# S5 stage: lag-block matmuls, their staging buffer and the stores to the kernel table moved from one partition quadrant to four

A Trainium2 kernel in raw Bass, reviewed for correctness before it was run.

## The reference

~~~python
import math
import jax
import jax.numpy as jnp
from jax import lax
import numpy as np
D_MODEL = 1024
BATCH = 1
SEQ = 128
DEPTH = 1
DEC_BATCH = 1
DEC_SEQ = 1024
PAST_LEN = 128
GRID_W = 64
GLA_HEADS = 4
GLA_KEY = D_MODEL // 2
GLA_VAL = D_MODEL
GLA_DK = GLA_KEY // GLA_HEADS
GLA_DV = GLA_VAL // GLA_HEADS
GATE_RANK = 16
GLA_TAU = 16.0
GLA_CHUNK = 64
S5_WIDTH = D_MODEL
S5_GROUP = 16
S5_GROUPS = S5_WIDTH // S5_GROUP
S5_STATE = 64
S5_CHUNK = 128
LRU_WIDTH = 3 * D_MODEL // 2
LRU_BLOCK = 128
LRU_BLOCKS = LRU_WIDTH // LRU_BLOCK
LRU_CONV = 4
LRU_C = 8.0
MLP_HIDDEN = 4 * D_MODEL
ALPHA = (2.0 * DEPTH) ** 0.25
BETA = (8.0 * DEPTH) ** -0.25
IN_WIDTHS = (GLA_KEY, GLA_KEY, GLA_VAL, GLA_VAL, 2 * GATE_RANK, S5_WIDTH, LRU_WIDTH, LRU_WIDTH, 3 * D_MODEL)
IN_COLS = sum(IN_WIDTHS)
kernel_name = "hybrid_gla_s5_rglru_flow_step"
F32 = jnp.float32
def _flip(z):
    return jnp.flip(z, axis=1)
def _in_splits():
    return tuple(int(i) for i in np.cumsum(IN_WIDTHS)[:-1])
def layer_norm(x, g, b, eps=1e-5):
    xf = x.astype(F32)
    mu = jnp.mean(xf, axis=-1, keepdims=True)
    var = jnp.mean(jnp.square(xf - mu), axis=-1, keepdims=True)
    y = (xf - mu) * lax.rsqrt(var + eps)
    return (y * g.astype(F32) + b.astype(F32)).astype(x.dtype)
def grid_pos_embed(n_tokens, dim):
    rows = n_tokens // GRID_W
    quarter = dim // 4
    omega = 1.0 / (10000.0 ** (jnp.arange(quarter, dtype=F32) / quarter))
    r = jnp.arange(rows, dtype=F32)[:, None, None] * omega
    cl = jnp.arange(GRID_W, dtype=F32)[None, :, None] * omega
    shape = (rows, GRID_W, quarter)
    emb = jnp.concatenate([jnp.broadcast_to(jnp.sin(r), shape), jnp.broadcast_to(jnp.cos(r), shape),
                           jnp.broadcast_to(jnp.sin(cl), shape), jnp.broadcast_to(jnp.cos(cl), shape)], axis=-1)
    return emb.reshape(rows * GRID_W, dim)
def gla_scan(q, k, v, log_a, s0):
    bsz, T, H, DK = q.shape
    DV = v.shape[-1]
    n = T // GLA_CHUNK
    def chunks(z):
        return z.reshape(bsz, n, GLA_CHUNK, H, z.shape[-1])
    q, k, v, log_a = chunks(q), chunks(k), chunks(v), chunks(log_a)
    cum = jnp.cumsum(log_a, axis=2)
    last = cum[:, :, -1:]
    q_dec = q * jnp.exp(cum)
    k_inv = k * jnp.exp(-cum)
    k_end = k * jnp.exp(last - cum)
    mask = jnp.tril(jnp.ones((GLA_CHUNK, GLA_CHUNK), dtype=bool))
    scores = jnp.where(mask, jnp.einsum("bnthk,bnshk->bnhts", q_dec, k_inv), 0.0)
    o_intra = jnp.einsum("bnhts,bnshv->bnthv", scores, v)
    upd = jnp.einsum("bnshk,bnshv->nbhkv", k_end, v)
    decay = jnp.exp(jnp.moveaxis(last[:, :, 0], 1, 0))
    def step(S, inp):
        d, u = inp
        return d[..., None] * S + u, S
    s_fin, s_start = lax.scan(step, s0, (decay, upd))
    o_inter = jnp.einsum("bnthk,nbhkv->bnthv", q_dec, s_start)
    return (o_intra + o_inter).reshape(bsz, T, H, DV), s_fin
def _complex_combine(e1, e2):
    a1r, a1i, b1r, b1i = e1
    a2r, a2i, b2r, b2i = e2
    return (a2r * a1r - a2i * a1i, a2r * a1i + a2i * a1r,
            a2r * b1r - a2i * b1i + b2r, a2r * b1i + a2i * b1r + b2i)
def _real_combine(e1, e2):
    return (e1[0] * e2[0], e2[0] * e1[1] + e2[1])
def s5_scan(u, lam_re, lam_im, log_step, b_re, b_im, c_re, c_im, s_re0, s_im0):
    bsz, T, G, I = u.shape
    n = T // S5_CHUNK
    step = jnp.exp(log_step)[:, None]
    mag = jnp.exp(lam_re * step)
    ang = lam_im * step
    ab_re, ab_im = mag * jnp.cos(ang), mag * jnp.sin(ang)
    den = jnp.square(lam_re) + jnp.square(lam_im)
    nr = ab_re - 1.0
    f_re = (nr * lam_re + ab_im * lam_im) / den
    f_im = (ab_im * lam_re - nr * lam_im) / den
    bb_re = f_re[..., None] * b_re - f_im[..., None] * b_im
    bb_im = f_re[..., None] * b_im + f_im[..., None] * b_re
    u_chunks = jnp.moveaxis(u.reshape(bsz, n, S5_CHUNK, G, I), 1, 0)
    def chunk_step(carry, u_c):
        s_re, s_im = carry
        x_re = jnp.einsum("bcgi,gpi->bcgp", u_c, bb_re)
        x_im = jnp.einsum("bcgi,gpi->bcgp", u_c, bb_im)
        x_re = x_re.at[:, 0].add(ab_re * s_re - ab_im * s_im)
        x_im = x_im.at[:, 0].add(ab_re * s_im + ab_im * s_re)
        a_re = jnp.broadcast_to(ab_re, x_re.shape)
        a_im = jnp.broadcast_to(ab_im, x_im.shape)
        _, _, h_re, h_im = lax.associative_scan(_complex_combine, (a_re, a_im, x_re, x_im), axis=1)
        y = jnp.einsum("bcgp,gip->bcgi", h_re, c_re) - jnp.einsum("bcgp,gip->bcgi", h_im, c_im)
        return (h_re[:, -1], h_im[:, -1]), y
    (s_re, s_im), ys = lax.scan(chunk_step, (s_re0, s_im0), u_chunks)
    return jnp.moveaxis(ys, 0, 1).reshape(bsz, T, G, I), s_re, s_im
def rglru_scan(x, gate_a, gate_i, lam, h0):
    log_a = -LRU_C * jax.nn.softplus(-lam) * jax.nn.sigmoid(gate_a)
    a = jnp.exp(log_a)
    b = jnp.sqrt(-jnp.expm1(2.0 * log_a)) * (jax.nn.sigmoid(gate_i) * x)
    b = b.at[:, 0].add(a[:, 0] * h0)
    _, h = lax.associative_scan(_real_combine, (a, b), axis=1)
    return h, h[:, -1]
def centred_depthwise_conv(x, w, bias):
    T = x.shape[1]
    left = LRU_CONV // 2
    right = LRU_CONV - 1 - left
    xp = jnp.pad(x, ((0, 0), (left, right), (0, 0)))
    return bias + sum(w[j] * xp[:, j:j + T] for j in range(LRU_CONV))
def mixer(h, lw, init):
    gla0, s5re0, s5im0, lru0 = [s.astype(F32) for s in init]
    bsz, T, _ = h.shape
    dt = h.dtype
    proj = h @ lw["w_in"]
    q, k, v, r, glr, u, lx, ly, gates = jnp.split(proj, _in_splits(), axis=-1)
    qh = q.astype(F32).reshape(bsz, T, GLA_HEADS, GLA_DK) * (GLA_DK ** -0.5)
    kh = k.astype(F32).reshape(bsz, T, GLA_HEADS, GLA_DK)
    vh = v.astype(F32).reshape(bsz, T, GLA_HEADS, GLA_DV)
    logits = jnp.einsum("bter,erk->btek", glr.astype(F32).reshape(bsz, T, 2, GATE_RANK),
                        lw["gla_w_gate"].astype(F32)) + lw["gla_b_gate"].astype(F32)
    log_a = (jax.nn.log_sigmoid(logits) / GLA_TAU).reshape(bsz, T, 2, GLA_HEADS, GLA_DK)
    o_f, sg_f = gla_scan(qh, kh, vh, log_a[:, :, 0], gla0[:, 0])
    o_b, sg_b = gla_scan(_flip(qh), _flip(kh), _flip(vh), _flip(log_a[:, :, 1]), gla0[:, 1])
    o = o_f + _flip(o_b)
    mu = jnp.mean(o, axis=-1, keepdims=True)
    var = jnp.mean(jnp.square(o - mu), axis=-1, keepdims=True)
    on = ((o - mu) * lax.rsqrt(var + 1e-5)).reshape(bsz, T, GLA_VAL)
    y_gla = (on * lw["gla_norm_g"].astype(F32) * jax.nn.silu(r.astype(F32))).astype(dt)
    uf = u.astype(F32)
    ug = uf.reshape(bsz, T, S5_GROUPS, S5_GROUP)
    s5p = [lw[nm].astype(F32) for nm in ("s5_b_re", "s5_b_im", "s5_c_re", "s5_c_im")]
    lam_re = lw["s5_lam_re"].astype(F32)
    lam_im = lw["s5_lam_im"].astype(F32)
    log_step = lw["s5_log_step"].astype(F32)
    ys_f, sr_f, si_f = s5_scan(ug, lam_re[0], lam_im[0], log_step[0], *s5p, s5re0[:, 0], s5im0[:, 0])
    ys_b, sr_b, si_b = s5_scan(_flip(ug), lam_re[1], lam_im[1], log_step[1], *s5p, s5re0[:, 1], s5im0[:, 1])
    ys = (ys_f + _flip(ys_b)).reshape(bsz, T, S5_WIDTH) + lw["s5_d"].astype(F32) * uf
    ys = jax.nn.gelu(ys).astype(dt)
    y_s5 = ys * jax.nn.sigmoid(ys @ lw["s5_w_glu"])
    xc = centred_depthwise_conv(lx, lw["lru_conv_w"], lw["lru_conv_b"]).astype(F32)
    xb = xc.reshape(bsz, T, LRU_BLOCKS, LRU_BLOCK)
    ga = jnp.einsum("btnc,encd->btend", xb, lw["lru_w_a"].astype(F32)).reshape(bsz, T, 2, LRU_WIDTH) \
        + lw["lru_b_a"].astype(F32)
    gi = jnp.einsum("btnc,encd->btend", xb, lw["lru_w_i"].astype(F32)).reshape(bsz, T, 2, LRU_WIDTH) \
        + lw["lru_b_i"].astype(F32)
    lam = lw["lru_lam"].astype(F32)
    hf, lf = rglru_scan(xc, ga[:, :, 0], gi[:, :, 0], lam[0], lru0[:, 0])
    hb, lb = rglru_scan(_flip(xc), _flip(ga[:, :, 1]), _flip(gi[:, :, 1]), lam[1], lru0[:, 1])
    y_lru = ((hf + _flip(hb)) * jax.nn.gelu(ly.astype(F32))).astype(dt)
    g_gla, g_s5, g_lru = jnp.split(jax.nn.sigmoid(gates), 3, axis=-1)
    merged = (g_gla * (y_gla @ lw["w_br_gla"]) + g_s5 * (y_s5 @ lw["w_br_s5"])
              + g_lru * (y_lru @ lw["w_br_lru"]))
    out = merged @ lw["w_out"]
    finals = (jnp.stack([sg_f, sg_b], axis=1), jnp.stack([sr_f, sr_b], axis=1),
              jnp.stack([si_f, si_b], axis=1), jnp.stack([lf, lb], axis=1))
    return out, finals
def trunk_layer(x, mod, lw, init):
    shift1, scale1, gate1, shift2, scale2, gate2 = jnp.split(mod[:, None, :], 6, axis=-1)
    mix, finals = mixer(x * (1 + scale1) + shift1, lw, init)
    x = layer_norm(ALPHA * x + gate1 * mix, lw["ln1_g"], lw["ln1_b"])
    hid = jnp.square(jax.nn.relu((x * (1 + scale2) + shift2) @ lw["w_mlp_in"]))
    x = layer_norm(ALPHA * x + gate2 * (hid @ lw["w_mlp_out"]), lw["ln2_g"], lw["ln2_b"])
    return x, finals
def setup_inputs(seed: int = 0) -> dict:
    key = jax.random.key(seed)
    ks = iter(jax.random.split(key, 64))
    L, D = DEPTH, D_MODEL
    def nrm(shape, scale):
        return scale * jax.random.normal(next(ks), shape, F32)
    def unif(shape, lo, hi):
        return jax.random.uniform(next(ks), shape, F32, lo, hi)
    lru_a8 = unif((L, 2, LRU_WIDTH), 0.9, 0.999)
    lru_s = lru_a8 ** (1.0 / LRU_C)
    inp = {}
    inp["x_prompt"] = nrm((BATCH, SEQ, D), 1.0)
    inp["x_sample"] = nrm((DEC_BATCH, DEC_SEQ, D), 1.0)
    inp["state_gla"] = nrm((DEC_BATCH, L, 2, GLA_HEADS, GLA_DK, GLA_DV), 1.0)
    inp["state_s5_re"] = nrm((DEC_BATCH, L, 2, S5_GROUPS, S5_STATE), 0.1)
    inp["state_s5_im"] = nrm((DEC_BATCH, L, 2, S5_GROUPS, S5_STATE), 0.1)
    inp["state_lru"] = nrm((DEC_BATCH, L, 2, LRU_WIDTH), 0.5)
    inp["c"] = nrm((DEC_BATCH, D), 1.0)
    inp["c_ctx"] = nrm((D,), 1.0)
    inp["w_ada"] = nrm((L, D, 6 * D), 0.5 * D ** -0.5)
    inp["b_ada"] = nrm((L, 6 * D), 0.02)
    inp["w_in"] = nrm((L, D, IN_COLS), D ** -0.5)
    inp["gla_w_gate"] = nrm((L, 2, GATE_RANK, GLA_KEY), GATE_RANK ** -0.5)
    inp["gla_b_gate"] = nrm((L, 2, GLA_KEY), 0.1)
    inp["gla_norm_g"] = 1.0 + nrm((L, GLA_VAL), 0.02)
    inp["s5_lam_re"] = -0.5 + nrm((L, 2, S5_GROUPS, S5_STATE), 0.01)
    inp["s5_lam_im"] = jnp.pi * jnp.arange(S5_STATE, dtype=F32) + nrm((L, 2, S5_GROUPS, S5_STATE), 0.01)
    inp["s5_log_step"] = unif((L, 2, S5_GROUPS), math.log(0.001), math.log(0.1))
    inp["s5_b_re"] = nrm((L, S5_GROUPS, S5_STATE, S5_GROUP), (2 * S5_GROUP) ** -0.5)
    inp["s5_b_im"] = nrm((L, S5_GROUPS, S5_STATE, S5_GROUP), (2 * S5_GROUP) ** -0.5)
    inp["s5_c_re"] = nrm((L, S5_GROUPS, S5_GROUP, S5_STATE), S5_STATE ** -0.5)
    inp["s5_c_im"] = nrm((L, S5_GROUPS, S5_GROUP, S5_STATE), S5_STATE ** -0.5)
    inp["s5_d"] = nrm((L, S5_WIDTH), 1.0)
    inp["s5_w_glu"] = nrm((L, S5_WIDTH, S5_WIDTH), S5_WIDTH ** -0.5)
    inp["lru_conv_w"] = nrm((L, LRU_CONV, LRU_WIDTH), LRU_CONV ** -0.5)
    inp["lru_conv_b"] = nrm((L, LRU_WIDTH), 0.02)
    inp["lru_w_a"] = nrm((L, 2, LRU_BLOCKS, LRU_BLOCK, LRU_BLOCK), LRU_BLOCK ** -0.5)
    inp["lru_b_a"] = nrm((L, 2, LRU_WIDTH), 0.1)
    inp["lru_w_i"] = nrm((L, 2, LRU_BLOCKS, LRU_BLOCK, LRU_BLOCK), LRU_BLOCK ** -0.5)
    inp["lru_b_i"] = nrm((L, 2, LRU_WIDTH), 0.1)
    inp["lru_lam"] = jnp.log(lru_s) - jnp.log1p(-lru_s)
    inp["w_br_gla"] = nrm((L, GLA_VAL, D), GLA_VAL ** -0.5)
    inp["w_br_s5"] = nrm((L, S5_WIDTH, D), S5_WIDTH ** -0.5)
    inp["w_br_lru"] = nrm((L, LRU_WIDTH, D), LRU_WIDTH ** -0.5)
    inp["w_out"] = nrm((L, D, D), BETA * D ** -0.5)
    inp["ln1_g"] = 1.0 + nrm((L, D), 0.02)
    inp["ln1_b"] = nrm((L, D), 0.02)
    inp["ln2_g"] = 1.0 + nrm((L, D), 0.02)
    inp["ln2_b"] = nrm((L, D), 0.02)
    inp["w_mlp_in"] = nrm((L, D, MLP_HIDDEN), D ** -0.5)
    inp["w_mlp_out"] = nrm((L, MLP_HIDDEN, D), BETA * MLP_HIDDEN ** -0.5)
    return inp
def reference(x_prompt, x_sample, state_gla, state_s5_re, state_s5_im, state_lru, c, c_ctx,
              w_ada, b_ada, w_in, gla_w_gate, gla_b_gate, gla_norm_g,
              s5_lam_re, s5_lam_im, s5_log_step, s5_b_re, s5_b_im, s5_c_re, s5_c_im, s5_d, s5_w_glu,
              lru_conv_w, lru_conv_b, lru_w_a, lru_b_a, lru_w_i, lru_b_i, lru_lam,
              w_br_gla, w_br_s5, w_br_lru, w_out, ln1_g, ln1_b, ln2_g, ln2_b, w_mlp_in, w_mlp_out):
    bp = x_prompt.shape[0]
    xp = x_prompt
    xs = x_sample + grid_pos_embed(x_sample.shape[1], D_MODEL).astype(x_sample.dtype)
    silu_ctx = jax.nn.silu(c_ctx)[None]
    silu_c = jax.nn.silu(c)
    zero_init = (jnp.zeros((bp, 2, GLA_HEADS, GLA_DK, GLA_DV), F32),
                 jnp.zeros((bp, 2, S5_GROUPS, S5_STATE), F32),
                 jnp.zeros((bp, 2, S5_GROUPS, S5_STATE), F32),
                 jnp.zeros((bp, 2, LRU_WIDTH), F32))
    fin_gla, fin_s5_re, fin_s5_im, fin_lru = [], [], [], []
    for l in range(DEPTH):
        lw = {"w_in": w_in[l], "gla_w_gate": gla_w_gate[l], "gla_b_gate": gla_b_gate[l],
              "gla_norm_g": gla_norm_g[l], "s5_lam_re": s5_lam_re[l], "s5_lam_im": s5_lam_im[l],
              "s5_log_step": s5_log_step[l], "s5_b_re": s5_b_re[l], "s5_b_im": s5_b_im[l],
              "s5_c_re": s5_c_re[l], "s5_c_im": s5_c_im[l], "s5_d": s5_d[l], "s5_w_glu": s5_w_glu[l],
              "lru_conv_w": lru_conv_w[l], "lru_conv_b": lru_conv_b[l], "lru_w_a": lru_w_a[l],
              "lru_b_a": lru_b_a[l], "lru_w_i": lru_w_i[l], "lru_b_i": lru_b_i[l], "lru_lam": lru_lam[l],
              "w_br_gla": w_br_gla[l], "w_br_s5": w_br_s5[l], "w_br_lru": w_br_lru[l], "w_out": w_out[l],
              "ln1_g": ln1_g[l], "ln1_b": ln1_b[l], "ln2_g": ln2_g[l], "ln2_b": ln2_b[l],
              "w_mlp_in": w_mlp_in[l], "w_mlp_out": w_mlp_out[l]}
        mod_ctx = silu_ctx @ w_ada[l] + b_ada[l]
        xp, fin = trunk_layer(xp, mod_ctx, lw, zero_init)
        fin_gla.append(fin[0])
        fin_s5_re.append(fin[1])
        fin_s5_im.append(fin[2])
        fin_lru.append(fin[3])
        mod_lat = silu_c @ w_ada[l] + b_ada[l]
        cache_l = (state_gla[:, l], state_s5_re[:, l], state_s5_im[:, l], state_lru[:, l])
        xs, _ = trunk_layer(xs, mod_lat, lw, cache_l)
    sdt = x_prompt.dtype
    new_state_gla = jnp.stack(fin_gla, axis=1).astype(sdt)
    new_state_s5_re = jnp.stack(fin_s5_re, axis=1).astype(sdt)
    new_state_s5_im = jnp.stack(fin_s5_im, axis=1).astype(sdt)
    new_state_lru = jnp.stack(fin_lru, axis=1).astype(sdt)
    return (xp, xs, new_state_gla, new_state_s5_re, new_state_s5_im, new_state_lru)
_drawn_inputs = setup_inputs
def setup_inputs(seed=0):
    import zlib
    import numpy as np
    out = dict(_drawn_inputs(seed))
    spreads = {}
    factors = {'state_gla': 8.0,
     'state_s5_re': 41.122,
     'state_s5_im': 42.036,
     'state_lru': 17.913,
     'gla_norm_g': 159.267,
     's5_lam_re': 80.13,
     's5_c_re': 38.1,
     's5_c_im': 37.474,
     's5_w_glu': 21.71,
     'lru_b_a': 3.789,
     'ln1_g': 7.841,
     'ln1_b': 7.992,
     'ln2_g': 7.175,
     'ln2_b': 19.53,
     's5_d': 4.206,
     'w_br_s5': 2.811}
    for name, (base, spread) in spreads.items():
        noise = np.random.default_rng([zlib.crc32(name.encode()), seed]).standard_normal(out[name].shape)
        drawn = base * np.exp(spread * noise) if base else spread * noise
        out[name] = jnp.asarray(drawn.astype(out[name].dtype))
    for name, factor in factors.items():
        out[name] = (out[name] * factor).astype(out[name].dtype)
    return out
~~~

## The kernel before

This version passed the check below.

Parts that the change does not touch are left out, as marked.

~~~python
from contextlib import ExitStack
import numpy as np
import concourse.bass as bass
from concourse import mybir
F32 = mybir.dt.float32
F32R = mybir.dt.float32r
I32 = mybir.dt.int32
ALU = mybir.AluOpType
ACT = mybir.ActivationFunctionType
P = 128
D = 1024
KD = D // P
TC = 128
TS = 1024
T = TC + TS
NB = 3
BW = T // NB
GRID_W = 64
ROWS = TS // GRID_W
ALPHA = 2.0 ** 0.25
LN_EPS = 1e-5
HEADS = 4
DK = 128
DV = 256
RANK = 16
GLA_TAU = 16.0
GCH = 64
NPAIR = T // P
LBLK = 12
CONV = 4
LRU_C = 8.0
NMOD1 = 2 * KD
NROW = KD - 1
LXW = T + 6
LXC = 2
LXS = TC + 5
XCW = LXW - CONV + 1
XCS = LXS - LXC
GROUPS = 64
S5P = 64
S5I = 16
SCH = 8
NCH = T // SCH
NCC = TC // SCH
NCS = TS // SCH
HID = 4 * D
HG = 4
NHG = HID // P // HG
UW = 1024
PROJ0 = 7
AHEAD = 3
AHEAD_BANK = (0, 1, 5, 6, 7, 2, 3, 4, 0)
GATE_BANK = (0, 1, 5)
AHEAD_UNITS = 5
U_AHEAD = 3
U_BANK = (0, 1, 2)
PAD_SLACK = 32
(PC_W, PC_B, PC_BA, PC_BI, PC_C, PC_H0, PC_NEG, PC_NEG2) = (0, 4, 5, 7, 9, 11, 13, 15)
NPC = 17
# ... lines 60 to 80 left out
class Early:
    COLS = 4 * T + HEADS * DK + 4 * HEADS + NPAIR + T // 2 + 2 * UW
    def __init__(self, nc, ctx):
        def sb(name, shape, dt=F32):
            return ctx.enter_context(nc.sbuf_tensor(name, shape, dt))
# ... lines 86 to 92 left out
class Core:
    def __init__(self, nc, ctx, dram):
        self.nc, self.ctx, self.dram = nc, ctx, dram
        self.zero = ctx.enter_context(nc.sbuf_tensor("zero", [P, 1], F32))[:, 0:1]
        self.psum = ctx.enter_context(nc.psum_tensor("bank", [P, 8 * 512], F32))
        self.bank = [self.psum[:, i * 512:(i + 1) * 512] for i in range(8)]
        self.stage, self.sems = 1, []
    def weight_buffers(self, ctx):
        self.raw, self.hi, self.lo = ([ctx.enter_context(self.nc.sbuf_tensor(f"w{self.stage}_{part}{s}", [P, UW], dt)) for s in range(2)]
                                      for part, dt in (("raw", F32), ("hi", F32R), ("lo", F32R)))
    def sem(self, name):
        self.sems.append(self.nc.alloc_semaphore(name=f"stage{self.stage}_{name}"))
# ... lines 105 to 168 left out
def modulate_and_lru(core, hhi, hlo, mod, lctx, gctx):
    nc, dram = core.nc, core.dram
    with ExitStack() as ctx:
        ctx.callback(core.end_stage)
        def sb(name, shape, dt=F32):
            return ctx.enter_context(nc.sbuf_tensor(name, shape, dt))
        def sem(name):
            return core.sem(name)
        NSR, NSC = 4, 5
        S = Stream(core, "lru")
        with ExitStack() as early:
            def tmp_sb(name, shape):
                return early.enter_context(nc.sbuf_tensor(name, shape, F32))
# ... lines 182 to 190 left out
        s5_lam = lctx.enter_context(nc.sbuf_tensor("lam", [P, 3, GROUPS], F32))
# ... lines 192 to 234 left out
        GN = 4 * NB
        NEXT = 2 * LBLK
        NCOL = NMOD1 - NROW
# ... lines 238 to 678 left out
def gla(core, hhi, hlo, pre, lam):
    nc, dram = core.nc, core.dram
    with ExitStack() as ctx:
        ctx.callback(core.end_stage)
        def sb(name, shape, dt=F32):
            return ctx.enter_context(nc.sbuf_tensor(name, shape, dt))
        def sem(name):
            return core.sem(name)
        S = Stream(core, "gla")
# ... lines 688 to 723 left out
        NSTEP = 2 * NPAIR
        STEPS = [(0, n) for n in range(NPAIR)] + [(1, 0)] + [(1, n) for n in range(NPAIR - 1, 0, -1)]
        PIECES = ((0, 1, 2), (0, 2, 1))
        LAST = HEADS - 1
        FREED_AT = {n: s for s, (d, n) in enumerate(STEPS) if d}
        VALUES = [list(range(NPAIR))] + [[0, 8, 7, 6, 5, 4, 1, 2, 3]] * LAST
        SILU = [(w, b) for w in range(2) for b in (2, 1, 0)]
        SILU_LAST = [(w, b) for b in (2, 1, 0) for w in range(2)]
        BEFORE = -1
        UNITS = [("glr", 0, 0), ("q", 0, 0), ("k", 0, 0), ("v", 0, 0), ("v", 0, 1)]
        SLOT = [0, 1, 0, 2, 1]
# ... lines 735 to 743 left out
        BANDS = [(u, b) for u, (kind, h, w) in enumerate(UNITS) if kind != "v"
                 for b in ((2, 1, 0) if kind == "r" else range(NB))]
        FIRST_BAND = {UNITS[u]: n for n, (u, b) in enumerate(BANDS) if n % NB == 0}
        PRE_BANDS = 3 * NB
# ... lines 748 to 787 left out
        PRE_GATES = [("gate", 0, 0, b) for b in range(NB)]
        PRE_ITEMS = [("value", 0, 0, 0), ("value", 0, 0, 1), ("value", 0, 0, 2), ("key", 0, 0, 0), ("value", 0, 0, 3),
                     ("key", 0, 0, 1), ("key", 0, 0, 2)]
        TAIL = [("var", LAST, 0, 1), ("var", LAST, 0, 2)]
        ITEM, FREED, AT_STEP = {}, [], {}
# ... lines 793 to 814 left out
        USED = {u: last_use(max(x for x in range(u) if SLOT[x] == SLOT[u])) for u in range(5, len(SLOT))}
# ... lines 816 to 1276 left out
                                keys(h + 1, 0)
                                ended(h + 1, 0, 0)
                            if s == 16:
                                ended(h + 1, 0, 1)
                                queries(h + 1, 0)
                            if s == 17:
                                ended(h + 1, 0, 2)
                        else:
                            if s in (14, 17):
                                spread(h, (s - 14) // 3)
                            if s == 16:
                                normalise(h, 0)
                            if s == 17:
                                resonate(h, 0)
                                resonate(h, 1)
                collect(LAST, NSTEP - 1)
                normalise(LAST, 1)
                spread(LAST, 2)
                resonate(LAST, 2)
                resonate(LAST, 3)
                normalise(LAST, 2)
                resonate(LAST, 4)
                resonate(LAST, 5)
G4 = 4
NBT = GROUPS // G4
LAGS = SCH + 1
KW = SCH * S5I
def s5_and_gates(core, hhi, hlo, lam):
    nc, dram = core.nc, core.dram
    with ExitStack() as ctx:
        ctx.callback(core.end_stage)
        def sb(name, shape, dt=F32):
            return ctx.enter_context(nc.sbuf_tensor(name, shape, dt))
        def sem(name):
            return core.sem(name)
        H1, H2 = slice(0, S5P), slice(S5P, P)
        UNITS_U, UNITS_G = KD, 3 * KD
        UNITS = UNITS_U + UNITS_G
        BANDS_U = NB * UNITS_U
        LEAD = 8
        HELD = 2
        LAST = NBT
        RESET = (NCC, NCS)
        S = Stream(core, "s5")
        S.raw, S.hi, S.lo = S.raw[::-1], S.hi[::-1], S.lo[::-1]
        pww = [sb(f"pww{c}", [P, GROUPS, SCH]) for c in "ri"]
        pq = [sb(f"pq{c}", [P, GROUPS, LAGS]) for c in "ri"]
        bb = [sb(f"bb{c}", [P, GROUPS, S5I]) for c in "ri"]
        cc = [sb(f"cc{c}", [P, GROUPS, S5I]) for c in "ri"]
        m8 = sb("m8", [P, GROUPS])
        inj = sb("inj", [P, 2, GROUPS])
        init = sb("s5_init", [P, 2, GROUPS])
        fins = sb("s5_fins", [P, 2, GROUPS])
        mask = sb("mask", [P, NCH])
        ident = sb("s5_ident", [P, P])
        gate = [sb(f"gate{s}", [P, T]) for s in range(2)]
        up = [g[:].rearrange("p (s c) -> p s c", s=SCH) for g in gate]
        with ExitStack() as early:
            def tmp_sb(name, shape):
                return early.enter_context(nc.sbuf_tensor(name, shape, F32))
            tmp_sb("lam_gap", [P, 3, GROUPS])
            sm = [tmp_sb(f"sm{n}", [P, GROUPS])[:] for n in range(8)]
            pw = [tmp_sb(f"pw{c}", [P, LAGS, GROUPS]) for c in "ri"]
            ptmp = [tmp_sb(f"ptmp{n}", [P, GROUPS, S5I]) for n in range(2)]
            cs = [tmp_sb(f"cs{n}", [P, 2, GROUPS]) for n in range(2)]
            sq = tmp_sb("phsq", [P, 2, GROUPS])
            blk = tmp_sb("blk", [P, P // S5I])
            blkt = tmp_sb("blkt", [P, P // S5I, S5I // 2])
            lagt = [tmp_sb(f"lagt{n}", [P, 4 * P]) for n in range(2)]
            lag0 = tmp_sb("lag0", [P, GROUPS * S5I // P, S5I])
            skip = tmp_sb("skip", [P, GROUPS * S5I // P, S5I])
            mul = tmp_sb("mul", [P, 8, 2, GROUPS])
            msw = tmp_sb("msw", [P, 8, 2, GROUPS])
            tabq = [tmp_sb(f"tabq{n}", [P, 2, 4 * G4, NCH]) for n in range(2)]
            tabt = tmp_sb("tabt", [P, 2, 4 * G4, NCC * 4])
        wt = [sb(f"wt{c}", [P, G4 * P]) for c in "ri"]
        wtmp = sb("wtmp", [P, G4 * P])
        win = sb("win", [P, 2 * G4, P])
        HN = NCH + 2
        def out_weights(s):
            return [sb(f"ca{s}{c}", [P, G4 * LAGS * S5I]) for c in "ri"]
        def input_buffer(s):
            return sb(f"ub{s}", [P, G4, NCH])
        def table_buffer(s):
            return sb(f"tab{s}", [P, 2, G4, NCH])
        ca = [out_weights(0)]
        bblk = [[sb(f"bblk{s}{c}", [P, G4, 2 * S5I]) for c in "ri"] for s in range(2)]
        catmp = sb("catmp", [P, G4 * LAGS * S5I])
        ca += [out_weights(1)]
        rt = [sb(f"rot{n}", [P, G4, NCH]) for n in range(2)]
        coef = sb("coef", [P, G4, NCH])
        sb("s5_pad", [P, 8])
        ub, tab = [input_buffer(0)], [table_buffer(0)]
        hn = [sb(f"hn{s}", [P, 2, G4, HN]) for s in range(2)]
        wias = [sb(f"wia{s}", [P, G4, P]) for s in range(2)]
        ub += [input_buffer(s) for s in (1, 2)]
        tab += [table_buffer(1)]
        yb = [sb(f"yb{s}", [P, G4, NCH]) for s in range(2)]
        kst = [sb(f"kst{s}", [32, G4, KW]) for s in range(2)]
        v = sb("s5v", [P, 2, G4, NCH])
        (p_in, act_p, trig, dve_s, pw_done, pq_done, bb_done, lag_mm, lag_done, lag_out, tab_done, tab_in0, tab_in1,
         band_done, band_free, item_done, item_free, w_done, w_free, wt_done, ca_done, pool_s, coef_done, bblk_done,
         scan_done, rot_done, fin_s, hn_done, kd_out, y_out0, y_out1, fin_out, const_done) = (
            sem(n) for n in (
                "p_in", "act_p", "trig", "dve_s", "pw_done", "pq_done", "bb_done", "lag_mm", "lag_done", "lag_out",
                "tab_done", "tab_in0", "tab_in1", "band_done", "band_free", "item_done", "item_free", "w_done", "w_free",
                "wt_done", "ca_done", "pool_s", "coef_done", "bblk_done", "scan_done", "rot_done", "fin_s", "hn_done",
                "kd_out", "y_out0", "y_out1", "fin_out", "const_done"))
        blk_clear = sem("blk_clear")
        tab_out = [sem(f"tab_out{s}") for s in range(2)]
        ub_in = [sem(f"ub_in{s}") for s in range(3)]
        wia_in = [sem(f"wia_in{s}") for s in range(2)]
        u_st = [sem(f"u_st{s}") for s in range(2)]
        gate_out = [sem(f"s5_gate_out{s}") for s in range(2)]
        tab_in, y_out = [tab_in0, tab_in1], [y_out0, y_out1]
        bank_r = core.psum[:, 4 * 512:6 * 512].rearrange("p (b x) -> p b x", b=2)
        bank_i = core.psum[:, 6 * 512:8 * 512].rearrange("p (b x) -> p b x", b=2)
        def w_view(bank):
            return bank[:, :, 0:2 * NCH].rearrange("p b (g c) -> p b g c", c=NCH)
        def two(ap):
            return ap.rearrange("p (b g) c -> p b g c", b=2)
        def v3(ap, a):
            return ap.rearrange("p (g a i) -> p g a i", g=G4, a=a)
        def bands(n, slot):
            per = [4 if k < 14 else 3 for k in range(LAST)] + [0]
            per[LAST] = NB * UNITS_G - LEAD - sum(per)
            first = BANDS_U + LEAD + sum(per[:n])
            cut = [first, first + 1, first + 2, first + 3, first + per[n]] if n < LAST else [first + per[n]] * 5
            if n == LAST:
                cut[0] = first
            return range(cut[slot], cut[slot + 1])
        T_ITEM, K_ITEM, Y_ITEM = [0], [], []
        count = 2
        for n in range(LAST + 1):
            if n + 1 < NBT:
                T_ITEM.append(count)
                count += 2
            if n < NBT:
                K_ITEM.append(count)
# ... lines 1416 to 1419 left out
        with nc.Block() as block:
            @block.sync
            def _(sync):
# ... lines 1423 to 1457 left out
                    if m > 2:
                        load_unit(m)
                    store_u(m - 2)
                load_unit(UNITS_U - 1)
                store_tab(0)
                sync.wait_ge(lag_done, 1)
                sync.dma_start(dram["kd"].rearrange("(b g) j d i -> (g j) b d i", g=P // S5I)[:, :, SCH - 1, :],
                               lag0[:]).then_inc(lag_out, 16)
                store_u(UNITS_U - 3)
                load_unit(UNITS_U)
                store_u(UNITS_U - 2)
                load_unit(UNITS_U + 1)
                store_tab(1)
                load_unit(UNITS_U + 2)
                store_u(UNITS_U - 1)
                load_unit(UNITS_U + 3)
                store_tab(2)
                sync.wait_ge(tab_out[0], 64)
                load_u(0)
                load_tab(0)
                load_unit(UNITS_U + 4)
                store_tab(3)
                sync.wait_ge(tab_out[1], 64)
                sync.wait_ge(lag_out, 16)
                sync.sem_inc(const_done, 1)
                def units_from(n):
                    first = [b for s in range(4) for b in bands(n, s)]
                    return [b // NB + 2 for b in first if b % NB == 0 and b // NB + 2 < UNITS]
                for n in range(LAST + 1):
                    for u in units_from(n):
                        load_unit(u)
                    if n + 1 < NBT:
                        if n >= 2:
                            sync.wait_ge(item_done, Y_ITEM[n - 2] + 1 + 1)
                        load_u(n + 1)
                        if n >= 1:
                            sync.wait_ge(rot_done, n)
                        load_tab(n + 1)
                    if n < NBT:
                        sync.wait_ge(item_free, K_ITEM[n] + 1)
                        kd = dram["kd"][n * G4:(n + 1) * G4].rearrange("g j d i -> j g (d i)")
                        ks = kst[n % 2]
                        sync.dma_start(kd[:, :, SCH * S5I:(2 * SCH - 1) * S5I],
                                       ks[0:S5I, :, 0:(SCH - 1) * S5I]).then_inc(kd_out, 16)
                        sync.dma_start(kd[:, :, 0:(SCH - 1) * S5I],
                                       ks[S5I:2 * S5I, :, S5I:SCH * S5I]).then_inc(kd_out, 16)
                    if n:
                        sync.wait_ge(item_free, Y_ITEM[n - 1] + 1 + 1)
                        m = n - 1
                        for t in range(SCH):
                            dst = dram["y_d"][m * G4 * S5I:(m + 1) * G4 * S5I].rearrange("(g i) t c -> i g t c", i=S5I)[:, :, t, :]
                            sync.dma_start(dst, yb[m % 2][t * S5I:(t + 1) * S5I]).then_inc(y_out[m % 2], 16)
                    if n < NBT:
                        sync.wait_ge(kd_out, 32 * n + 32)
                        if n >= 2:
                            sync.wait_ge(item_done, Y_ITEM[n - 2] + 1 + 1)
                        for s in range(SCH):
                            d0 = (SCH - 1 - s) * S5I
                            sync.dma_start(wias[n % 2][s * S5I:(s + 1) * S5I], kd[:, :, d0:d0 + P]).then_inc(wia_in[n % 2], 16)
                sync.wait_ge(fin_s, 2 * NBT)
                sync.dma_start(dram["new_s5"], fins[:]).then_inc(fin_out, 16)
                sync.wait_ge(fin_out, 16)
                for s in range(2):
                    sync.wait_ge(y_out[s], 128 * (NBT // 2))
                    sync.wait_ge(gate_out[s], 16 * (UNITS_G // 2))
            @block.gpsimd
            def _(pool):
                st = Chain(pool, pool_s)
                def input_weights(n):
                    gs = slice(n * G4, (n + 1) * G4)
                    if n == 0:
                        pool.wait_ge(tab_done, 1)
                        pool.wait_ge(pq_done, 4)
                    else:
                        pool.wait_ge(item_done, T_ITEM[n - 1] + 1 + 1)
                    w4 = [v3(wt[c][:], SCH) for c in range(2)]
                    x4 = v3(wtmp[:], SCH)
                    wsb = [pww[c][:, gs, :].unsqueeze(3).to_broadcast([P, G4, SCH, S5I]) for c in range(2)]
                    bbb = [bb[c][:, gs, :].unsqueeze(2).to_broadcast([P, G4, SCH, S5I]) for c in range(2)]
                    st.mark(pool.tensor_tensor(w4[0], wsb[0], bbb[0], ALU.mult))
                    st(pool.tensor_tensor(x4, wsb[1], bbb[1], ALU.mult))
                    st(pool.tensor_tensor(w4[0], w4[0], x4, ALU.subtract))
                    st.mark(pool.tensor_tensor(w4[1], wsb[0], bbb[1], ALU.mult))
                    st(pool.tensor_tensor(x4, wsb[1], bbb[0], ALU.mult))
                    st(pool.tensor_tensor(w4[1], w4[1], x4, ALU.add))
                    pool.sem_inc(wt_done, 1)
                def splits(bs):
                    for b in bs:
                        if b % NB == NB - 1 and b // NB + 2 < UNITS:
                            S.split_lo(pool, b // NB + 2, b // NB % 2)
                st(pool.memset(mask[:], 1.0))
                st(pool.memset(mask[:, 0:1], 0.0))
                st(pool.memset(mask[H1, RESET[0]:RESET[0] + 1], 0.0))
                st(pool.memset(mask[H2, RESET[1]:RESET[1] + 1], 0.0))
# ... lines 1552 to 1564 left out
            def _(pe):
# ... lines 1566 to 1571 left out
                        pe.wait_ge(band_free, n - 1)
                    out = core.bank[n % 2][:, 0:BW]
                    cols = slice(b * BW, (b + 1) * BW)
                    for k in range(KD):
                        w = slice(k * P, (k + 1) * P)
                        for x, (wts, r) in enumerate(((S.hi, hhi), (S.hi, hlo), (S.lo, hhi))):
                            mm = pe.matmul(out, wts[par][:, w], r[:, k, cols],
                                           start=(k == 0 and x == 0), stop=(k == KD - 1 and x == 2))
                    mm.then_inc(band_done, 1)
                def item(k):
                    if k >= 2:
                        pe.wait_ge(item_free, k - 1)
                    return core.bank[2 + k % 2]
                def transposes(n):
                    pe.wait_ge(wt_done, n + 1)
                    for x in range(2):
                        out = item(T_ITEM[n] + x)
                        for y in range(4):
                            g, c = 2 * x + y // 2, y % 2
                            mm = pe.transpose(out[:, y * P:(y + 1) * P], wt[c][:, g * P:(g + 1) * P], ident[:])
                        mm.then_inc(item_done, 1)
                def inputs(n):
                    pe.wait_ge(item_free, T_ITEM[n] + 1 + 1)
                    pe.wait_ge(ub_in[n % 3], 128 * (n // 3 + 1))
                    if n:
                        pe.wait_ge(w_free, n)
                    for g in range(G4):
                        o0 = (g % 2) * NCH
                        for c in range(2):
                            out = core.bank[4 + 2 * c + g // 2]
                            pe.matmul(out[H1, o0:o0 + NCH], win[:, 2 * g + c, H1], ub[n % 3][:, g, :], start=True, stop=True)
                            mm = pe.matmul(out[H2, o0:o0 + NCH], win[:, 2 * g + c, H2], ub[n % 3][:, g, ::-1],
                                           start=True, stop=True)
                    mm.then_inc(w_done, 1)
                def lag_blocks(n):
                    pe.wait_ge(ca_done, n + 1)
                    pe.wait_ge(bblk_done, n + 1)
                    par = n % 2
                    cav = [v3(x[:], LAGS) for x in ca[par]]
                    out = item(K_ITEM[n])
                    for g in range(G4):
                        for c in range(2):
                            mm = pe.matmul(out[0:2 * S5I, g * KW:(g + 1) * KW], bblk[par][c][:, g, :],
                                           cav[c][:, g, 1:LAGS, :].rearrange("p a i -> p (a i)"), start=(c == 0), stop=(c == 1))
                    mm.then_inc(item_done, 1)
                def outputs(n):
                    par = n % 2
                    cav = [v3(x[:], LAGS) for x in ca[par]]
                    pe.wait_ge(wia_in[par], 128 * (n // 2 + 1))
                    pe.wait_ge(hn_done, 2 * n + 2)
                    for x in range(2):
                        bk = item(Y_ITEM[n] + x)
                        for g in (2 * x, 2 * x + 1):
                            out = bk[:, (g % 2) * NCH:(g % 2 + 1) * NCH]
                            pe.matmul(out, wias[par][:, g, :], ub[n % 3][:, g, :], start=True, stop=False)
                            for c in range(2):
                                mm = pe.matmul(out, cav[c][:, g, 1:LAGS, :].rearrange("p a i -> p (a i)"),
                                               hn[par][:, c, g, 1:NCH + 1], start=False, stop=(c == 1))
                        mm.then_inc(item_done, 1)
                for b in range(U_AHEAD, BANDS_U // 2):
                    band(b)
                pe.wait_ge(bb_done, 1)
                pe.wait_ge(p_in, 16 * 11)
                for t in range(GROUPS * S5I // P):
                    gs = slice(t * P // S5I, (t + 1) * P // S5I)
                    for c in range(2):
                        mm = pe.matmul(core.bank[4 + 2 * c + t // 4][:, t % 4 * P:(t % 4 + 1) * P],
                                       bb[c][:, gs, :].rearrange("p g i -> p (g i)"),
                                       cc[c][:, gs, :].rearrange("p g i -> p (g i)"), start=True, stop=True)
                mm.then_inc(lag_mm, 1)
                for b in range(BANDS_U // 2, BANDS_U + LEAD - HELD):
                    band(b)
                pe.wait_ge(lag_done, 1)
                transposes(0)
                for b in range(BANDS_U + LEAD - HELD, BANDS_U + LEAD):
                    band(b)
                for n in range(LAST + 1):
                    if n < NBT:
                        inputs(n)
                    for b in bands(n, 0):
                        band(b)
                    if n + 1 < NBT:
                        transposes(n + 1)
# ... lines 1655 to 1665 left out
            def _(act):
# ... lines 1667 to 1679 left out
                    act.activation(pww[c][H2], pw[c][H2, 0:SCH, :].rearrange("p l g -> p g l"), ACT.Copy).then_inc(pq_done, 1)
                def output_powers(c):
                    act.activation(pq[c][H1], pw[c][H1].rearrange("p l g -> p g l"), ACT.Copy)
                    act.activation(pq[c][H2, :, 0:1], pw[c][H2, 0:1, :].rearrange("p l g -> p g l"), ACT.Copy)
                    act.activation(pq[c][H2, :, SCH:0:-1], pw[c][H2, 1:LAGS, :].rearrange("p l g -> p g l"),
                                   ACT.Copy).then_inc(pq_done, 1)
                def evac_u(n):
                    u, b = divmod(n, NB)
                    if b == 0 and u >= 2:
                        act.wait_ge(u_st[u % 2], 16 * (u // 2))
                    act.wait_ge(band_done, 3 + n + 1)
                    nb = BW // SCH
                    act.activation(up[u % 2][:, :, b * nb:(b + 1) * nb],
                                   core.bank[U_BANK[n] if n < U_AHEAD else n % 2][:, 0:BW].rearrange("p (c s) -> p s c", s=SCH),
                                   ACT.Copy).then_inc(band_free, 1)
                    ahead(n)
                def evac_gate(n):
                    u, b = divmod(n, NB)
                    j = u - UNITS_U
                    par = u % 2
                    if b == 0:
                        if j < 2:
                            act.wait_ge(u_st[par], 16 * (UNITS_U // 2))
                        else:
                            act.wait_ge(gate_out[par], 16 * (j // 2))
                    act.wait_ge(band_done, 3 + n + 1)
                    act.activation(gate[par][:, b * BW:(b + 1) * BW], core.bank[n % 2][:, 0:BW],
                                   ACT.Sigmoid).then_inc(band_free, 1)
                    ahead(n)
                    if b == NB - 1:
                        act.wait_ge(band_free, n + 1)
                        act.dma_start(dram["gates"][j], gate[par][:]).then_inc(gate_out[par], 16)
                def evac_t(n):
                    for x in range(2):
                        k = T_ITEM[n] + x
                        act.wait_ge(item_done, k + 1)
                        act.activation(win[:, 4 * x:4 * x + 4, :], core.bank[2 + k % 2][:, :].rearrange("p (a m) -> p a m", a=4),
                                       ACT.Copy).then_inc(item_free, 1)
                def evac_k(n):
                    if n >= 2:
                        act.wait_ge(kd_out, 32 * (n - 1))
                    if n == 0:
                        act.wait_ge(const_done, 1)
                    k = K_ITEM[n]
                    act.wait_ge(item_done, k + 1)
                    act.activation(kst[n % 2][:], core.bank[2 + k % 2][0:2 * S5I, :].rearrange("p (g a) -> p g a", a=KW),
                                   ACT.Copy).then_inc(item_free, 1)
                def resets(n):
                    gs = slice(n * G4, (n + 1) * G4)
                    h = hn[n % 2]
                    act.wait_ge(rot_done, n + 1)
                    act.activation(fins[H1, :, gs], h[H1, :, :, 1 + RESET[0]], ACT.Copy).then_inc(fin_s, 1)
                    act.activation(fins[H2, :, gs], h[H2, :, :, 0], ACT.Copy).then_inc(fin_s, 1)
                    act.wait_ge(fin_s, 2 * n + 2)
                    act.activation(h[H1, :, :, 1 + RESET[0]], init[H1, :, gs], ACT.Copy).then_inc(hn_done, 1)
                    act.activation(h[H2, :, :, NCH], init[H2, :, gs], ACT.Copy).then_inc(hn_done, 1)
                def evac_y(n):
                    if n >= 2:
                        act.wait_ge(y_out[n % 2], 128 * (n // 2))
                    for x in range(2):
                        k = Y_ITEM[n] + x
                        act.wait_ge(item_done, k + 1)
                        act.activation(yb[n % 2][:, 2 * x:2 * x + 2, :],
                                       core.bank[2 + k % 2][:, 0:2 * NCH].rearrange("p (g c) -> p g c", c=NCH),
                                       ACT.Gelu_apprx_tanh).then_inc(item_free, 1)
                def decay(n):
                    if n:
                        act.wait_ge(scan_done, n)
                    for g in range(G4):
                        ins = act.activation(coef[:, g, :], mask[:], ACT.Copy, scale=m8[:, n * G4 + g:n * G4 + g + 1])
                    ins.then_inc(coef_done, 1)
                def b_blocks(n):
                    gs = slice(n * G4, (n + 1) * G4)
                    for c in range(2):
                        act.activation(bblk[n % 2][c][H1, :, 0:S5I], bb[c][H1, gs, :], ACT.Copy)
                        ins = act.activation(bblk[n % 2][c][H2, :, S5I:2 * S5I], bb[c][H2, gs, :], ACT.Copy)
                    ins.then_inc(bblk_done, 1)
                for b in range(BANDS_U):
                    evac_u(b)
                    if b == 6:
                        act.wait_ge(pw_done, 1)
                        act.wait_ge(p_in, 16 * 11)
                    if b in (6, 7):
                        input_powers(b - 6)
                    if b in (9, 10):
                        output_powers(b - 9)
                for b in range(BANDS_U, BANDS_U + LEAD - HELD):
# ... lines 1767 to 1798 left out
            def _(dve):
                st = Chain(dve, dve_s)
                TT, TS_, STT = dve.tensor_tensor, dve.tensor_scalar, dve.scalar_tensor_tensor
                M, A_, SB = ALU.mult, ALU.add, ALU.subtract
# ... lines 1803 to 1807 left out
                ROUND = 1.5 * 2.0 ** 23
# ... lines 1809 to 1918 left out
                for q in range(4):
                    gs = slice(4 * G4 * q, 4 * G4 * (q + 1))
                    NG = 4 * G4
# ... lines 1922 to 1937 left out
                    if q == 0:
                        lag_zero()
                        for s in range(2):
                            for c in range(2):
                                st.mark(dve.memset(bblk[s][c][:], 0.0))
                        st.sync()
                        dve.sem_inc(blk_clear, 1)
# ... lines 1945 to 2003 left out
def merge_and_mlp(core, mod, x1):
    nc, dram = core.nc, core.dram
    with ExitStack() as ctx:
        ctx.callback(core.end_stage)
        def sb(name, shape, dt=F32):
            return ctx.enter_context(nc.sbuf_tensor(name, shape, dt))
# ... lines 2010 to 2013 left out
        ORDER = [list(range(8)), [8, 9, 10, 11, 0, 1, 2, 3, 4, 5, 6, 7], [8, 9, 10, 11, 0, 1, 2, 3],
                 [4, 5, 6, 7, 8, 9, 10, 11], list(range(8))]
        USED = [0, 64, 160, 224, 288]
        FILL = [0, 8, 20, 28, 36]
        UNIT = [0, 8, 24, 32, 40]
        S = Stream(core, "mrg")
# ... lines 2020 to 2026 left out
        NLATE = 6 * KD - NMOD1
# ... lines 2028 to 2060 left out
        WHI = [S.hi[0][:], S.hi[1][:]] + [yhi[:, n, 0:UW] for n in (8, 9, 10, 11, 0, 1)]
        WLO = [S.lo[0][:], S.lo[1][:]] + [ylo[:, n, 0:UW] for n in (8, 9, 10, 11, 0, 1)]
        OUT_ORDER = [[4, 5, 0, 1, 2, 3, 6, 7], [6, 7, 0, 1, 2, 3, 4, 5], [4, 5, 0, 1, 6, 7, 2, 3]]
        U0 = UNIT[OUT]
        OUT_UNITS = [(4, 0), (5, 1), (0, 2), (1, 3), (2, 4), (3, 5), (6, 0), (7, 1), (4, 0), (5, 1), (6, 0), (7, 1)]
        M0 = U0 + len(OUT_UNITS)
        UG = 2 * HG
        END = M0 + UG * NHG
        SLOT = {U0 + n: slot for n, (_, slot) in enumerate(OUT_UNITS)}
# ... lines 2070 to 2072 left out
        VISITS = []
# ... lines 2074 to 2091 left out
        AT = {v[:4]: n for n, v in enumerate(VISITS)}
        FREED, EVAC, counts = [], {}, {"act": 0, "dve": 0, "in": 0}
        LAST_USE, HI_AFTER = {}, {}
# ... lines 2095 to 2109 left out
        TAIL = len(VISITS) - NB * KD
# ... lines 2111 to 2161 left out
        with nc.Block() as block:
# ... lines 2163 to 2281 left out
            def _(pe):
# ... lines 2283 to 2306 left out
                def ready(n):
# ... lines 2308 to 2313 left out
                    else:
                        eng, count = FREED[n - 6]
                        pe.wait_ge(act_free if eng == "act" else dve_free, count)
                def products(n, ks, first, last, w0, rhi, rlo):
                    kind, i, x, b, u = VISITS[n]
                    out = core.bank[n % 6][:, 0:BW]
                    for k in ks:
                        if kind == "mix" and n < 2:
                            pe.wait_ge(filled, FILL[OUT] + k + 1)
# ... lines 2323 to 2325 left out
                        for y, (wt, r) in enumerate(((WHI, rhi), (WHI, rlo), (WLO, rhi))):
                            mm = pe.matmul(out, wt[SLOT[u]][:, w], r[:, k, band_cols(b)],
                                           start=(k == first and y == 0), stop=(k == last and y == 2))
                    if ks[-1] == last:
                        mm.then_inc(vis_mm, 1)
                def visit(n):
# ... lines 2332 to 2375 left out
            def _(act):
# ... lines 2377 to 2451 left out
                def square(q, b):
# ... lines 2453 to 2456 left out
                    for half in range(2):
                        ks = slice(half * KD // 2, (half + 1) * KD // 2)
                        act.wait_ge(cent_done, 2 * q + half + 1)
                        act.activation(sq[:, ks, :], x1[:, ks, band_cols(b)], ACT.Square).then_inc(sq_done, 1)
                def rstd(q):
                    act.wait_ge(var_mm, q + 1)
# ... lines 2463 to 2467 left out
                    act.activation(dev, dev, ACT.Exp, scale=-0.5).then_inc(rs_done, 1)
                def high(b, ks):
                    for k in ks:
                        act.wait_ge(xh_done, KD * b + k + 1)
                        for c, c0, c1 in parts(b):
                            ins = act.activation(sq[:, k, c0 - b * BW:c1 - b * BW], x1[:, k, c0:c1], ACT.Identity,
                                                 scale=gmod[:, k, c:c + 1], bias=bmod[:, k, c:c + 1])
                        ins.then_inc(t_done, 1)
                    for k in ks:
                        act.wait_ge(t_done, KD * b + k + 1)
                        act.activation(yhi[:, k, band_cols(b)], sq[:, k, :], ACT.Copy).then_inc(h_hi, 1)
# ... lines 2479 to 2766 left out
def build(nc, dram):
    with ExitStack() as ctx:
        core = Core(nc, ctx, dram)
        mod = ctx.enter_context(nc.sbuf_tensor("mod", [P, 6 * KD, 2], F32))
        with ExitStack() as hctx:
            hhi = hctx.enter_context(nc.sbuf_tensor("hhi", [P, KD, T], F32R))
            hlo = hctx.enter_context(nc.sbuf_tensor("hlo", [P, KD, T], F32R))
# ... lines 2774 to 2779 left out
        x1 = ctx.enter_context(nc.sbuf_tensor("x1", [P, KD, T], F32))
# ... lines 2781 to 2866 left out
SCRATCH = {"gates": (3 * KD, P, T), "y_lru": (LBLK + 1, P, T), "y_gla": (KD + 2, P, T), "y_s5": (KD, P, T),
           "u_d": (D, SCH, NCH), "y_d": (D, SCH, NCH),
           "s5_tab": (NBT, P, 2, G4, NCH), "kd": (GROUPS, S5I, 2 * SCH - 1, S5I)}
OUTPUTS = {"new_lru": (P, 2, LBLK), "new_gla": (2 * HEADS, DK, DV), "new_s5": (P, 2, GROUPS), "y": (KD, P, T)}
def kernel(**inputs):
# ... lines 2872 to 2875 left out
    for name, a in layout(inputs).items():
        arrays[f"in_{name}"] = a
        dram[name] = nc.dram_tensor(f"in_{name}", a.shape, mybir.dt.from_np(a.dtype), kind="ExternalInput").ap()
    for name, shape in SCRATCH.items():
        dram[name] = nc.dram_tensor(f"mid_{name}", shape, F32, kind="Internal").ap()
    for name, shape in OUTPUTS.items():
        dram[name] = nc.dram_tensor(f"out_{name}", shape, F32, kind="ExternalOutput").ap()
# ... lines 2883 to 2890 left out
~~~

## The change

The per-batch lag blocks of the S5 convolution used to fill 32 PSUM partitions by 512 columns. They now fill 128 partitions by 128 columns, one group per 32-partition quadrant, with the real and imaginary passes as the outer loop so that neighbouring matmuls use different column tiles of the array. ScalarE then evacuates a quarter of the columns per lane. The stores to `kd` become two per group, the semaphore counts scale through `KD_DMAS`, and `kst_pad` keeps later buffers at their old addresses.

~~~diff
--- before.py
+++ after.py
@@ -1313,8 +1313,9 @@
         UNITS_U, UNITS_G = KD, 3 * KD
         UNITS = UNITS_U + UNITS_G
         BANDS_U = NB * UNITS_U
         LEAD = 8
+        KD_DMAS = 16 * 2 * G4
         HELD = 2
         LAST = NBT
         RESET = (NCC, NCS)
         S = Stream(core, "s5")
@@ -1371,9 +1372,10 @@
         wias = [sb(f"wia{s}", [P, G4, P]) for s in range(2)]
         ub += [input_buffer(s) for s in (1, 2)]
         tab += [table_buffer(1)]
         yb = [sb(f"yb{s}", [P, G4, NCH]) for s in range(2)]
-        kst = [sb(f"kst{s}", [32, G4, KW]) for s in range(2)]
+        kst = [sb(f"kst{s}", [P, KW]) for s in range(2)]
+        sb("kst_pad", [P, 2 * (G4 - 1) * KW])
         v = sb("s5v", [P, 2, G4, NCH])
         (p_in, act_p, trig, dve_s, pw_done, pq_done, bb_done, lag_mm, lag_done, lag_out, tab_done, tab_in0, tab_in1,
          band_done, band_free, item_done, item_free, w_done, w_free, wt_done, ca_done, pool_s, coef_done, bblk_done,
          scan_done, rot_done, fin_s, hn_done, kd_out, y_out0, y_out1, fin_out, const_done) = (
@@ -1494,22 +1496,25 @@
                             sync.wait_ge(rot_done, n)
                         load_tab(n + 1)
                     if n < NBT:
                         sync.wait_ge(item_free, K_ITEM[n] + 1)
+                        kd = dram["kd"][n * G4:(n + 1) * G4].rearrange("g j d i -> g j (d i)")
+                        ks = kst[n % 2]
+                        for g in range(G4):
+                            r0 = 2 * S5I * g
+                            sync.dma_start(kd[g, :, SCH * S5I:(2 * SCH - 1) * S5I],
+                                           ks[r0:r0 + S5I, 0:(SCH - 1) * S5I]).then_inc(kd_out, 16)
+                            sync.dma_start(kd[g, :, 0:(SCH - 1) * S5I],
+                                           ks[r0 + S5I:r0 + 2 * S5I, S5I:SCH * S5I]).then_inc(kd_out, 16)
                         kd = dram["kd"][n * G4:(n + 1) * G4].rearrange("g j d i -> j g (d i)")
-                        ks = kst[n % 2]
-                        sync.dma_start(kd[:, :, SCH * S5I:(2 * SCH - 1) * S5I],
-                                       ks[0:S5I, :, 0:(SCH - 1) * S5I]).then_inc(kd_out, 16)
-                        sync.dma_start(kd[:, :, 0:(SCH - 1) * S5I],
-                                       ks[S5I:2 * S5I, :, S5I:SCH * S5I]).then_inc(kd_out, 16)
                     if n:
                         sync.wait_ge(item_free, Y_ITEM[n - 1] + 1 + 1)
                         m = n - 1
                         for t in range(SCH):
                             dst = dram["y_d"][m * G4 * S5I:(m + 1) * G4 * S5I].rearrange("(g i) t c -> i g t c", i=S5I)[:, :, t, :]
                             sync.dma_start(dst, yb[m % 2][t * S5I:(t + 1) * S5I]).then_inc(y_out[m % 2], 16)
                     if n < NBT:
-                        sync.wait_ge(kd_out, 32 * n + 32)
+                        sync.wait_ge(kd_out, KD_DMAS * (n + 1))
                         if n >= 2:
                             sync.wait_ge(item_done, Y_ITEM[n - 2] + 1 + 1)
                         for s in range(SCH):
                             d0 = (SCH - 1 - s) * S5I
@@ -1608,11 +1613,11 @@
                     pe.wait_ge(bblk_done, n + 1)
                     par = n % 2
                     cav = [v3(x[:], LAGS) for x in ca[par]]
                     out = item(K_ITEM[n])
-                    for g in range(G4):
-                        for c in range(2):
-                            mm = pe.matmul(out[0:2 * S5I, g * KW:(g + 1) * KW], bblk[par][c][:, g, :],
+                    for c in range(2):
+                        for g in range(G4):
+                            mm = pe.matmul(out[2 * S5I * g:2 * S5I * (g + 1), 0:KW], bblk[par][c][:, g, :],
                                            cav[c][:, g, 1:LAGS, :].rearrange("p a i -> p (a i)"), start=(c == 0), stop=(c == 1))
                     mm.then_inc(item_done, 1)
                 def outputs(n):
                     par = n % 2
@@ -1716,15 +1721,14 @@
                         act.activation(win[:, 4 * x:4 * x + 4, :], core.bank[2 + k % 2][:, :].rearrange("p (a m) -> p a m", a=4),
                                        ACT.Copy).then_inc(item_free, 1)
                 def evac_k(n):
                     if n >= 2:
-                        act.wait_ge(kd_out, 32 * (n - 1))
+                        act.wait_ge(kd_out, KD_DMAS * (n - 1))
                     if n == 0:
                         act.wait_ge(const_done, 1)
                     k = K_ITEM[n]
                     act.wait_ge(item_done, k + 1)
-                    act.activation(kst[n % 2][:], core.bank[2 + k % 2][0:2 * S5I, :].rearrange("p (g a) -> p g a", a=KW),
-                                   ACT.Copy).then_inc(item_free, 1)
+                    act.activation(kst[n % 2][:], core.bank[2 + k % 2][:, 0:KW], ACT.Copy).then_inc(item_free, 1)
                 def resets(n):
                     gs = slice(n * G4, (n + 1) * G4)
                     h = hn[n % 2]
                     act.wait_ge(rot_done, n + 1)
~~~

## The check

The check is the build for the chip, then a run in the instruction-level simulator with its race detector on. The run must end, and the outputs must be finite and agree with the reference within bounds. The ways it can end:

A. it passes
B. a data race: two accesses to the same memory (SBUF, PSUM or DRAM) that nothing orders, a PSUM bank conflict among them
C. a semaphore race: a wait that different increments can meet, or an increment or clear that is not ordered with a wait and can change what the wait sees
D. deadlock or hang: instructions wait on each other for ever, whether the build finds the cycle, the simulator stops, or the run times out
E. NaN or inf turns up in an output or on the way
F. wrong values: finite, but they differ from the reference by more than the check allows
G. a read of memory that was never written or still holds another tile's data, or an access out of bounds
H. the build refuses the kernel: no space, an operand or instruction that the hardware rules do not allow, or a check of the builder such as low-precision accumulation
I. the chip stops the program with an error

## The review, before the run

**PSUM accumulation.** The four groups are now open together in one bank. `start=(c == 0)` runs for g = 0..3 before any c = 1 matmul. The Trainium skill's PSUM page gives the zero region as one 2 KiB bank times the 32-partition quadrants written. Group g writes partitions 32g to 32g+31, exactly one quadrant, so no start clears another group's bits. Had the groups stayed side by side in columns of one quadrant, the new loop order would have lost the c = 0 products. A model that cleared the whole bank would lose them here too. Each element still receives c = 0 and then c = 1, so the numerics are unchanged.

**Matmul operands.** The outputs start at partitions 0, 32, 64 and 96, with M = 32, K = 128, N = 128. The TensorE page lists all four as legal column tiles. The operands are F32, and `inputs` already places F32 outputs at partition 64 through `H2`. Start partition 96 is not seen elsewhere in the visible code and no tile position is passed, so it deserves the least trust: a builder that infers only 0/32/64 would refuse it.

**Bank reuse.** `item(k)` waits `item_free >= k-1`, so item k-2 in the same bank has been evacuated, whichever quadrants it used. `mm.then_inc(item_done, 1)` sits on c = 1, g = 3, the last matmul issued, and matmuls complete in order. `evac_k` reads `[:, 0:KW]`, all of which the eight matmuls wrote. There is no unwritten read and no bank conflict.

**Layout.** Row 32g+j of `kst` holds what was row j, column block g. `kd[g, :, 128:240]` takes `ks[32g:32g+16, 0:112]`, and `kd[g, :, 0:112]` takes `ks[32g+16:32g+32, 16:128]`. Both sides are [16, 112]. Columns 112 to 127 remain `lag0`'s, and `lag_out` is waited on before the loop. The `j g (d i)` view of `kd` is rebuilt before the `wias` loads, so those are unchanged.

**Semaphore counts.** There are 2 stores × 4 groups × 16 = 128 = `KD_DMAS` per batch. Sync waits `KD_DMAS * (n + 1)` before it loads `wias`: 128 at n = 0, 2048 at n = 15. `evac_k(n)` waits `KD_DMAS * (n - 1)`, meaning batches 0 to n-2 have landed, which frees `kst[n % 2]`. Batch n-1's stores cannot help meet that value, because sync issues them only after its own wait for the same total. The eight stores share a semaphore, but every wait is for a complete batch total. Sync's `item_free >= K_ITEM[n] + 1` orders the evacuation before the stores. No visible wait keeps the old factor of 32.

**SBUF footprint and aliasing.** Before: 2 × 4 × 128 × 4 = 4096 bytes per partition. After: 2 × 512 + 3072 = 4096 bytes, so `v` does not move. Counting from the start of `early`, `kst` begins at byte 64928 and both slots end at 65952. `tabq1` covers 49184 to 67616, so both slots lie inside it, within the byte range old `kst0` already covered. What is new is partitions 32 to 127. The first `evac_k` waits `const_done`, which sync raises only after `tab_out[1] >= 64`, and that covers the stores of `tabq1` on every partition. `kst[1]` is written later on the same engine. `kst1` no longer touches `tabt`; the unused pad does.

**Deadlock.** The order of items, waits and engines is unchanged. `evac_k(n)` depends on sync's trip n-2, as before. The extra stores add issue time only.

Remaining doubt: how builder and simulator treat column tile 96, and groups open in separate quadrants of one bank.

A 75%, B 4%, C 2%, D 2%, E 1%, F 4%, G 1%, H 10%, I 1%

Forecast: A

## The result

The version passed the check. It also gave the right result on a Trainium2 chip.

## Which parts matter

Each of these was run through the same check:

- the change without its part at lines 1498 to 1503 (from `kd = dram["kd"][n * G4:(n + 1) * G4].rearrange("g j d i -> j g (d i)")`) of the kernel before: was refused by the build ("IndexError: too many indices for AP: access pattern is 2-dimensional, but 3 were indexed /   line 2884, in kernel: build(nc, dram) /   line 2780, in build: s5_and_gates(core, hhi, hlo, lam)")
- the change without its part at lines 1511 to 1511 (from `sync.wait_ge(kd_out, 32 * n + 32)`) of the kernel before: failed with a semaphore race ("SemaphoreRace: SP (I-9809) waits for semaphore $135 stage3_kd_out >= 32, which can be met by SP (I-9800) (incremented it to 16), SP (I-9801) (incremented it to 32) and also by SP (I-9806) (incremented it to 112), SP (I-9807) (incremented it to 128): on hardware the wait may pass after either.")
- the change without its part at lines 1720 to 1726 (from `act.wait_ge(kd_out, 32 * (n - 1))`) of the kernel before: was refused by the build ("AssertionError: activation partition size mismatch: AP[0] has 128 partitions, AP[1] has 32 partitions /   line 2784, in build: s5_and_gates(core, hhi, hlo, lam) /   line 1670, in s5_and_gates: @block.scalar")

## Why

The result shows a pass in the simulator and a right answer on a Trainium2 chip. Five places carried the risk.

**Four accumulation groups open in one bank.** With `for c in range(2):` outside `for g in range(G4):`, all four `start=(c == 0)` matmuls run before any c = 1 matmul. Group g writes `out[2 * S5I * g:2 * S5I * (g + 1), 0:KW]`, which is partitions 32g to 32g+31, exactly one quadrant. The Trainium skill's page "PSUM — Partial Sum Buffer" gives the cleared region as one bank times the quadrants written. So no start clears the written-bits of another group.

The small slip here would be the new loop order with the old side-by-side columns in partitions 0 to 31. The starts of g = 1, 2, 3 would then clear the bits of earlier groups. By the same rule, groups 0 to 2 would overwrite their c = 0 product and only group 3 would add. That variant was not run.

**Stores to `kd` before the `wias` loads.** Each trip issues two stores for each of four groups, each adding 16, so 128 = `KD_DMAS`. `sync.wait_ge(kd_out, KD_DMAS * (n + 1))` asks for every increment issued up to that point, so it cannot pass while any of these stores is in flight.

A run decides this one. With `sync.wait_ge(kd_out, 32 * n + 32)` left in place, the detector reported that the wait for 32 "can be met by SP (I-9800) (incremented it to 16), SP (I-9801) (incremented it to 32) and also by SP (I-9806) (incremented it to 112), SP (I-9807) (incremented it to 128)". The value 32 is the wait of trip n = 0. I-9800 to I-9807 are eight instructions, and the last brings the count to 128. Any two of the eight stores could satisfy 32.

**Reuse of `kst`.** `evac_k(n)` overwrites the slot that trip n-2 stored from, after `act.wait_ge(kd_out, KD_DMAS * (n - 1))`. That value is the full total of trips 0 to n-2. Sync issues the stores of trip n-1 only after passing the same total itself in trip n-2, so later stores cannot stand in for earlier ones. A factor of 32 left only in this wait was not run. The run that left out this part also restored the old activation, so the build refused it first: "activation partition size mismatch: AP[0] has 128 partitions, AP[1] has 32 partitions".

**Layout agreement.** The staging buffer, the evacuation and the stores must change together. Rows 32g to 32g+15, columns 0 to 111, go to `kd` columns 128 to 239. Rows 32g+16 to 32g+31, columns 16 to 127, go to columns 0 to 111. Both sides are [16, 112], and columns 112 to 127 stay with `lag0`. Leaving the old stores in place was refused with "IndexError: too many indices for AP: access pattern is 2-dimensional, but 3 were indexed". The visible code rebuilds the `j g (d i)` view afterwards, so the loads read as before.

**Address aliasing.** `kst` and `kst_pad` together take 4096 bytes per partition, as the old pair did, so `v` keeps its address. The new slots sit at bytes 64928 to 65952 from the start of `early`, inside `tabq1`, now on all 128 partitions. `act.wait_ge(const_done, 1)` precedes the first write, and sync raises `const_done` after `sync.wait_ge(tab_out[1], 64)`. The body of `store_tab` is left out above. That this wait covers all of `tabq1` therefore cannot be counted from the printed code and rests on the clean run.

The evidence does not isolate the matmul change or the pad, since neither was left out alone. It also does not show whether the new form is faster.

## On a chip

A simulator pass leaves open whether silicon clears written-bits per quadrant and lets four column tiles write one bank close together; the Trainium skill's page "PSUM — Partial Sum Buffer" supports both. The chip run of this version gave the right result, so neither point went wrong in that run, while any gain in time is not shown.

## The review in hindsight

The forecast was right. Two steps decided it. One was "Group g writes partitions 32g to 32g+31, exactly one quadrant, so no start clears another group's bits". The other was the count "2 stores × 4 groups × 16 = 128", held against both waits. The run with the old sync wait confirms that the second was a real hazard.

There are small flaws. That "the new loop order would have lost the c = 0 products" overstates the side-by-side case. By the zero-region rule, groups 0 to 2 would lose them, while group 3, started last, would keep its own. The doubt about column tile 96 concerned the builder, not the rule the review had just cited, which lists 96 as legal; the build accepted it. The claim that `tab_out[1] >= 64` covers the stores of `tabq1` "on every partition" was stated as fact, though the body of `store_tab` is left out.

## What to carry to other kernels

When one transfer is split into several on the same semaphore, rescale every wait to the full total of the transfers it must cover, and check that no later transfer on that semaphore can be issued before that total is met; a partial count can be met by different ones of the transfers, as the run with the old wait showed. When a loop order opens several accumulation groups at once in one PSUM bank, each with its own start, check that each lies in its own 32-partition quadrants, since a start clears bits over the bank times the quadrants it writes. When a staging buffer changes shape, follow its producer and all its consumers: here the build refused two half-changed versions, but the stale count got past it and the race detector reported it.
